# A change to a kernel

A Trainium2 kernel in raw Bass. Each change is traced through the code before it is run; then its result is given, and at the end why.

## The inputs

From the reference program:

~~~python
D_MODEL = 1024
BATCH = 1
SEQ = 256
DEPTH = 2
HEAD_DIM = 64
BLOCK_Q = 128
ROPE_THETA = 10000.0
LN_EPS = 1e-5
N_SB_HEADS = D_MODEL // (2 * HEAD_DIM)
N_DSA_HEADS = D_MODEL // (2 * HEAD_DIM)
N_IDX_HEADS = 4
IDX_DIM = 64
DSA_TOPK_MAX = 256
N_DIFF_HEADS = D_MODEL // (2 * HEAD_DIM)
DIFF_DIM = HEAD_DIM
D_FF = ((-(-8 * D_MODEL // 3)) + 255) // 256 * 256
SB_W = N_SB_HEADS * HEAD_DIM
DSA_W = N_DSA_HEADS * HEAD_DIM
EVEN_SPLITS = (SB_W, SB_W, SB_W, DSA_W, HEAD_DIM, HEAD_DIM, N_IDX_HEADS * IDX_DIM, IDX_DIM, N_IDX_HEADS)
EVEN_IN = sum(EVEN_SPLITS)
EVEN_OUT = SB_W + DSA_W
DIFF_W = N_DIFF_HEADS * 2 * DIFF_DIM
N_EVEN = (DEPTH + 1) // 2
N_ODD = DEPTH // 2
ALPHA = (2 * DEPTH) ** 0.25
BETA = (8 * DEPTH) ** -0.25
F32 = jnp.float32
DEPTH_2 = 1
N_META = 16
HGRN_HEADS = 8
HGRN_EXPAND = 128
HGRN_FDIM = HGRN_HEADS * HGRN_EXPAND
HGRN_VDIM = D_MODEL
HGRN_HEAD_V = HGRN_VDIM // HGRN_HEADS
CONV_DIM = D_MODEL
CONV_WIDTH = 3
D_FF_2 = 2816
FFN_CONV_WIDTH = 3
def setup_inputs(seed=0):
    out = dict(first_inputs(seed))
    for name, value in second_inputs(seed + 1).items():
        if name != "x":
            out[name + "_2"] = value
    return out
def setup_inputs(seed=0):
    import zlib
    import numpy as np
    out = dict(_drawn_inputs(seed))
    spreads = {}
    factors = {'lam_q1': 187.456,
     'lam_k1': 36.576,
     'lam_q2': 8.0,
     'lam_k2': 8.0,
     'subln_g': 8.0,
     'lb_param_2': 8.0,
     'attn_norm_w_2': 2.86,
     'hgrn_norm_w_2': 31.603,
     'ffn_norm_w_2': 13.736,
     'ffn_conv_b_2': 20.764,
     'final_norm_w_2': 21.499}
    for name, (base, spread) in spreads.items():
        noise = np.random.default_rng([zlib.crc32(name.encode()), seed]).standard_normal(out[name].shape)
        drawn = base * np.exp(spread * noise) if base else spread * noise
        out[name] = jnp.asarray(drawn.astype(out[name].dtype))
    for name, factor in factors.items():
        out[name] = (out[name] * factor).astype(out[name].dtype)
    return out
~~~

## The kernel

This version passes the check below. Parts that the changes do not touch are left out, as marked.

~~~python
from contextlib import ExitStack
import math
import numpy as np
import concourse.bass as bass
from concourse import mybir
ACT = mybir.ActivationFunctionType
ALU = mybir.AluOpType
AX = mybir.AxisListType
F32 = mybir.dt.float32
F32R = mybir.dt.float32r
I32 = mybir.dt.int32
U32 = mybir.dt.uint32
D = 1024
S = 256
M0 = 16
L2 = M0 + S
LC = L2 + 2
FF = 2816
KD = 8
KF = 22
ALPHA = 4.0 ** 0.25
LAMBDA_INIT = 0.8 - 0.6 * math.exp(-0.3)
EPS1 = 1e-5
EPS2 = 1e-6
NEG = -3.0e38
TOPK = 64
IDX_SCALE = 0.125
BIG = -1.0e30
MAGIC = 1.5 * 2.0 ** 23
TWO_PI = 2.0 * math.pi
# ... lines 31 to 33 left out
SET_EXP = "natural_log_exp_and_others"
SET_SILU = "silu_and_others"
SET_SIG = "sigmoid_and_others"
TOK = slice(M0, L2)
TILES = (slice(0, 128), slice(128, 384))
K_ID, K_INV, K_SGN, K_ONE, K_TRI, K_LM, K_OWN, K_MSB, K_MC, K_END = 0, 128, 129, 130, 162, 290, 370, 402, 530, 658
V_BM, V_LMG, V_LMB, V_LFG, V_LFB, V_SUB, V_HG, V_C = 0, 96, 112, 128, 144, 160, 161, 162
V_LB, V_AN, V_CW, V_FN, V_FCW, V_FCB, V_END = 170, 186, 194, 218, 226, 292, 314
FIRST_MODS = 8
BY_VECTOR = {18, 19, *range(22, 38), 46, 47}
MODS = [(0, ch, s) for s in range(4) for ch in (1, 0)] + [(0, ch, s) for ch in (2, 4, 3, 5) for s in range(4)]
MODS += [(1, ch, s) for ch in (1, 0, 2, 4, 3, 5) for s in range(4)]
def constants():
# ... lines 47 to 56 left out
    c[:, K_OWN:K_OWN + 32] = np.tile(np.eye(32), (4, 1))
# ... lines 58 to 62 left out
    def __init__(self, handle):
        self.handle, self.n, self.due = handle, 0, {0: 0.0}
def due(*marks):
    return max(counter.due[n] for counter, n in marks)
def cols(ap):
    n = 1
    for s in ap.shape[1:]:
        n *= s
    return n
def psum(ap):
    return "PSUM" in str(ap.space).upper()
def columns(*scalars):
    return sum(isinstance(s, bass.AP) for s in scalars)
class Engine:
    LAG, WAKE = 0.13, 0.0
    def __init__(self, engine, handle):
        self.e, self.done, self.clock, self.last, self.mark = engine, Counter(handle), 0.0, None, None
    def wait_ge(self, counter, n):
        if n > 0:
            self.e.wait_ge(counter.handle, n)
            if counter.due[n] + self.WAKE > self.clock:
                self.clock = counter.due[n] + self.WAKE
        return self
    def queued(self, instruction, length):
        self.last, self.mark = instruction, None
        self.clock += length
        return self
    def inc(self, counter=None):
        if self.mark is None:
            counter = counter or self.done
            counter.n += 1
            counter.due[counter.n] = self.clock + self.LAG
            self.last.then_inc(counter.handle, 1)
            self.mark = counter, counter.n
        assert counter is None or counter is self.mark[0]
        return self.mark
    def settle(self):
        return self.wait_ge(*self.inc())
class Tensor(Engine):
    LAG, WAKE = 0.17, 0.07
    def mm(self, out, lhsT, rhs, start, stop, pos=None):
        kw = {} if pos is None else {"tile_position": pos}
        length = cols(out) / 2400.0 + 0.0015 if rhs.dtype == F32R else max(cols(out), cols(lhsT)) / (1200.0 if lhsT.shape[0] == 64 else 600.0) + 0.003
        return self.queued(self.e.matmul(out, lhsT, rhs, start=start, stop=stop, skip_group_check=True, **kw), length if pos is None else max(length * cols(lhsT) / 128, 0.048))
    def tr(self, out, in_, ident):
        return self.queued(self.e.transpose(out, in_, ident), 0.115)
class Scalar(Engine):
    def act(self, out, in_, func, bias=0.0, scale=1.0, accum=None):
        kw = {} if accum is None else {"accum_out": accum}
        if func != ACT.Copy:
            kw["bias"] = bias
        length = (0.05 if psum(in_) else 0.09) + cols(in_) / 1200.0 + 0.093 * (columns(bias, scale) + (accum is not None))
        return self.queued(self.e.activation(out, in_, func, scale=scale, **kw), length)
    def table(self, name):
        self.clock += 1.28
        self.e.preload_act_table_set(name)
class Vector(Engine):
    RATE, FAST = 960.0, 1920.0
    def one(self, out, in_):
        return 0.07 + cols(out) / (self.RATE if psum(in_) else self.FAST)
    def copy(self, out, in_):
        return self.queued(self.e.tensor_copy(out, in_), self.one(out, in_))
    def memset(self, ap, value):
        return self.queued(self.e.memset(ap, value), 0.01 + cols(ap) / self.FAST)
    def tt(self, out, a, b, op):
        return self.queued(self.e.tensor_tensor(out, a, b, op), 0.07 + cols(out) / self.RATE)
    def ts(self, out, a, s1, op0, s2=None, op1=None):
        length = self.one(out, a) + 0.06 * columns(s1, s2)
        if s2 is None:
            return self.queued(self.e.tensor_scalar(out, a, s1, None, op0), length)
        return self.queued(self.e.tensor_scalar(out, a, s1, s2, op0, op1), length)
    def stt(self, out, a, s, b, op0, op1):
        return self.queued(self.e.scalar_tensor_tensor(out, a, s, b, op0, op1), 0.07 + cols(out) / self.RATE + 0.06 * columns(s))
    def red(self, out, in_, op, negate=False):
        return self.queued(self.e.tensor_reduce(out, in_, AX.X, op, negate=negate), 0.07 + cols(in_) / self.RATE)
    def recip(self, out, in_):
        return self.queued(self.e.reciprocal(out, in_), 0.07 + cols(out) / self.RATE)
    def max8(self, out, in_):
        return self.queued(self.e.max(out, in_), 0.07 + cols(in_) / self.RATE)
    def strike(self, out, best, in_, value):
        return self.queued(self.e.match_replace(out, best, in_, value), 0.07 + cols(in_) / self.RATE)
    def where(self, out, mask, data):
        return self.queued(self.e.copy_predicated(out, mask, data), 0.07 + cols(out) / self.RATE)
class Loader(Vector):
    RATE, FAST = 410.0, 1100.0
    end = 0.0
    def dma(self, out, in_, counter):
        Loader.end = max(Loader.end, self.clock + 0.9) + out.shape[0] * cols(out) * 4 / 360.0e3
        counter.n += 16
        counter.due[counter.n] = Loader.end + 0.95
        self.e.dma_start(out, in_).then_inc(counter.handle, 16)
        return counter, counter.n
    def causal(self, ap):
        return self.queued(self.e.affine_select(ap, ap, [[-1, 128]], ALU.is_ge, NEG, 0, 1), 0.3)
class Track:
    def __init__(self, bits):
        self.bits, self.at, self.over = bits, 0.0, False
    def go(self, now):
        while not self.over and self.at <= now:
            at = next(self.bits, "over")
            if at == "over":
                self.over = True
            elif at is None:
                return
            else:
                self.at = at
class Plan:
    def __init__(self):
        self.slots, self.halves = [], []
    def slot(self, w, n0, n, k0=0, k=KD):
        self.slots.append((w.rearrange("(k p) n -> p k n", p=128)[:, k0:k0 + k, n0:n0 + n], k, n))
        return len(self.slots) - 1
    def use(self, *pairs):
        self.halves += pairs
    def whole(self, *slots):
        for s in slots:
            self.use((s, 0), (s, 1))
    def together(self, *slots):
        self.use(*[(s, h) for h in (0, 1) for s in slots])
def plan_weights(D_):
    p = Plan()
    W = D_["w_in_even"][0]
# ... lines 185 to 193 left out
    def out_small(w, order):
        s = [p.slot(w, 256 * g, 256) for g in range(4)]
        a, b = order
        p.use(*[(s[g], h) for g in range(3) for h in (a, b)], (s[3], 0), (s[3], 1))
        return s
    def ffn(l):
        gate, up = [], []
        for s in range(KF // 2):
            gate.append(p.slot(D_["w_gate"][l], 256 * s, 256))
            up.append(p.slot(D_["w_up"][l], 256 * s, 256))
            p.together(gate[s], up[s])
        down = [[p.slot(D_["w_down"][l], 256 * j, 256, k0, k) for k0, k in ((0, 8), (8, 8), (16, 6))] for j in range(4)]
        for d in down:
            p.whole(*d)
        return gate, up, down
    p.even_out = out_small(D_["w_out_even"][0], (0, 1))
    p.ffn0 = ffn(0)
    W = D_["w_in_odd"][0]
# ... lines 212 to 217 left out
    W = D_["w_in_2"][0]
# ... lines 219 to 245 left out
RAW, UNITS = 3, 8
def allocate(nc, ctx):
    m = Memory()
    def sb(name, shape, dt=F32, c=ctx):
        return c.enter_context(nc.sbuf_tensor(name, shape, dt))[:]
# ... lines 251 to 256 left out
    m.CST = sb("CST", [128, K_MSB])
# ... lines 258 to 328 left out
    m.ps = [ctx.enter_context(nc.psum_tensor(f"ps{i}", [128, 512], F32))[:] for i in range(8)]
# ... lines 330 to 334 left out
def diag(ps):
    return ps.rearrange("p (b n) -> p b n", n=256)[:, :, 0:128]
def bc(ap, n):
    return ap.unsqueeze(1).to_broadcast([ap.shape[0], n, ap.shape[1]])
def pair(ap):
    return ap.rearrange("p (b n) -> p b n", b=2)
class Kernel:
    pass
def turn(k, idle=False):
    now = k.pe.clock
    for t in list(k.tracks):
        t.go(now)
        if t.over:
            k.tracks.remove(t)
    weights_ahead(k)
    needed = k.mods_queued < k.mods_soon
    if needed and k.quiet < 3 and not k.sums_first or idle and not k.summing and (needed or k.mods_queued not in BY_VECTOR):
        k.mods.go(now)
def pace(k, when):
    for _ in range(20000):
        at = when()
        if at is not None and at <= k.pe.clock:
            return
        before = k.pe.clock
        turn(k, True)
        if k.pe.clock == before:
            k.pe.clock += 0.05
    raise RuntimeError("the queues wait for each other")
def start(k, bits, first=False):
    t = Track(bits)
    k.tracks.insert(0 if first else len(k.tracks), t)
    return t
def free(k, *banks):
    return all(k.bank[b].n == k.uses[b] for b in banks)
def read_out(k, *banks):
    return due(*((k.bank[b], k.uses[b]) for b in banks))
def emptied(k, *banks):
    while not free(k, *banks):
        yield None
    yield read_out(k, *banks)
    if not free(k, *banks):
        yield from emptied(k, *banks)
def fill(k, *banks):
    assert free(k, *banks)
    for b in banks:
        k.pe.wait_ge(k.bank[b], k.uses[b])
        k.uses[b] += 1
def fill_next(k, *banks):
    pace(k, lambda: read_out(k, *banks) if free(k, *banks) else None)
    fill(k, *banks)
def step(k, slot):
    return 4 if k.plan.slots[slot][1] > 2 else 1
def load_slot(k):
    n = k.loads
    src, rows, width = k.plan.slots[n]
    r = n % RAW
    if n >= RAW:
        k.sp.wait_ge(*k.low[k.plan.last_half[n - RAW]])
    k.sp.dma(k.m.raw[r][:, 0:rows * width].rearrange("p (k n) -> p k n", k=rows), src, k.raw_in[r])
    k.loads += 1
def half_parts(k, n):
    m = k.m
    slot, h = k.plan.halves[n]
    _, rows, width = k.plan.slots[slot]
    k0 = h * step(k, slot)
    kk = min(rows, k0 + step(k, slot)) - k0
    return m.raw[slot % RAW][:, k0 * width:(k0 + kk) * width], m.hi[n % UNITS][:, 0:kk * width], m.lo[n % UNITS][:, 0:kk * width]
def split_high(k):
    n = len(k.high)
    slot, _ = k.plan.halves[n]
    raw, hi, _ = half_parts(k, n)
    k.act.wait_ge(k.raw_in[slot % RAW], 16 * (slot // RAW + 1))
    if n >= UNITS:
        k.act.wait_ge(*k.multiplied[n - UNITS])
    k.high[n] = k.act.act(hi, raw, ACT.Copy).inc()
def split_low(k):
    n = len(k.low)
    raw, hi, lo = half_parts(k, n)
    k.low[n] = k.dve.wait_ge(*k.high[n]).tt(lo, raw, hi.bitcast(F32), ALU.subtract).inc()
def weights_ahead(k):
# ... lines 415 to 418 left out
    while len(k.low) < len(k.high) and due(k.high[len(k.low)]) <= max(now, k.dve.clock) + 0.1:
        split_low(k)
    while len(k.high) < len(plan.halves):
        n = len(k.high)
# ... lines 423 to 430 left out
        if k.quiet and n - k.begun >= 4 - k.quiet:
            return
        split_high(k)
def spare(k):
    while len(k.low) - k.begun < (3, 3, 2, 1)[2 if k.hold and not k.quiet else k.quiet]:
        yield None
def half_of(k, slot, h):
    n = k.plan.number[slot, h]
    pace(k, lambda: due(k.high[n], k.low[n]) if n in k.low else None)
    k.begun = max(k.begun, n + 1)
    _, rows, width = k.plan.slots[slot]
    kk = min(rows, (h + 1) * step(k, slot)) - h * step(k, slot)
    view = lambda a: a[n % UNITS][:, 0:kk * width].rearrange("p (k n) -> p k n", k=kk)
    return n, view(k.m.hi), view(k.m.lo)
def multiply(k, jobs, ks, x, x0, xs, x_low, first, last, fresh=False, spent=(0, 1), read=None):
    pe = k.pe
    for n, i in enumerate(ks):
        pace(k, lambda: due(x_low[x0 + i]) if x_low[x0 + i] else None)
        if fresh:
            pe.wait_ge(*x_low[x0 + i])
# ... lines 451 to 472 left out
def blocks(k, banks, slot, xs, fresh=False):
    m = k.m
    n = xs.stop - xs.start
    shared = len(banks) == 1
    fill_next(k, *banks)
    jobs = [(m.ps[banks[0]][:, i * n:i * n + n] if shared else m.ps[banks[i]][:, 0:n], slot, slice(i * 128, i * 128 + 128), i == 0 or not shared) for i in range(2)]
    return multiply(k, jobs, range(KD), (m.hH, m.hL), 0, xs, k.h_low, True, True, fresh)
def rows(k, b, slot):
# ... lines 481 to 488 left out
                pe.wait_ge(*k.high[number])
            pe.mm(o, m.hH[:, i, xs], hi[:, i % 4, :], i == 0 and r == 0, False)
            pe.mm(o, m.hL[:, i, xs], hi[:, i % 4, :], False, False)
            if r == 0 and i % 4 == 0:
                pe.wait_ge(*k.low[number])
            pe.mm(o, m.hH[:, i, xs], lo[:, i % 4, :], False, i == KD - 1)
            turn(k)
        if i % 4 == 3:
            k.multiplied[number] = pe.inc()
    return pe.inc()
def keep_clock(k, n):
    ones = k.m.ones.rearrange("p a n -> p (a n)")
    for _ in range(n):
        k.pe.mm(k.m.ps[0][:, 0:256], ones[:, 0:128], ones[:, 0:256], True, True)
def begin(k):
    pe, act, dve, pool, sp, m, D_ = k.pe, k.act, k.dve, k.pool, k.sp, k.m, k.D
    RV = m.RV
    vec = lambda a: a.rearrange("l (r p) -> (l r) p", p=128)
    k.rows_in = k.meta_in = k.rope_tables = None
    rows_ = [(2, 16 * i, vec(D_[n])) for i, n in enumerate(("ln_mix_g", "ln_mix_b", "ln_ffn_g", "ln_ffn_b"))]
    rows_ += [(2, 64, D_["subln_g"]), (2, 65, D_["hgrn_norm_w_2"])]
    rows_ += [(3, 0, vec(D_["lb_param_2"])), (3, 16, vec(D_["attn_norm_w_2"])),
              (3, 24, D_["conv_w_2"].rearrange("o l (r p) -> (o l r) p", p=128)), (3, 48, vec(D_["ffn_norm_w_2"]))]
    rows_ += [(4, 0, D_["ffn_conv_w_2"].rearrange("o l (r p) -> (o l r) p", p=128)), (4, 66, vec(D_["ffn_conv_b_2"]))]
    rows_ += [(5, i, D_[n]) for i, n in enumerate(("lam_q1", "lam_k1", "lam_q2", "lam_k2"))]
    c_in = k.act_dma.dma(RV[0:8, 0, :], vec(D_["c"]), k.into["c"])
    ident_in = k.act_dma.dma(m.CST[:, 0:K_TRI], D_["cst"][:, 0:K_TRI], k.into["ident"])
    bm_in = k.act_dma.dma(RV[0:96, 1, :], vec(D_["b_mod"]), k.into["bm"])
    k.first_loads = list("mmxwwmmwwmmwwmmww")
    load_first(k)
    x_in = sp.dma(m.XR, D_["x"].rearrange("b (t p) d -> p (b t) d", p=128), k.into["x"])
    k.first_loads.pop(0)
    load_first(k)
    sp.dma(m.CST[:, K_TRI:K_MSB], D_["cst"][:, K_TRI:K_MSB], k.into["cst"])
    cst_in = sp.dma(m.MSK, D_["cst"][:, K_MSB:K_END], k.into["cst"])
    ident = m.CST[:, K_ID:K_ID + 128]
    dve.memset(m.ones[:, 0, :], 1.0 / D)
    dve.memset(m.ones[:, 1, :], 1.0 / 512)
    dve.memset(m.ones[:, 2, :], 1.0 / 128)
    dve.memset(m.ones[:, 3, :], -1.0)
    dve.memset(m.eps[:, 0:1], EPS1)
    k.ones_done = dve.memset(m.eps[:, 1:2], EPS2).inc()
    act.table(SET_SILU)
    fill(k, 4, 5, 6)
    pe.wait_ge(*k.ones_done)
    keep_clock(k, 1)
    c_turned = pe.wait_ge(*c_in).wait_ge(*ident_in).tr(m.ps[4][:, 0:8], RV[0:8, 0, :], ident[0:8, 0:8]).inc()
    silu = act.wait_ge(*c_turned).act(m.ST[:, 0:8], m.ps[4][:, 0:8], ACT.Silu).inc()
    k.silu_c = dve.wait_ge(*silu).copy(m.SC32, m.ST[:, 0:8].unsqueeze(2).to_broadcast([128, KD, 32])).inc()
    keep_clock(k, 3)
    bm_turned = pe.wait_ge(*bm_in).tr(m.ps[5][:, 0:96], RV[0:96, 1, :], ident[0:96, 0:96]).inc()
    bm = dve.wait_ge(*bm_turned).copy(m.V[:, 0:96], m.ps[5][:, 0:96]).inc()
    keep_clock(k, 5)
    dve.settle()
    for l in range(2):
        for ch in (1, 4):
            v = m.V[:, l * 48 + ch * 8:l * 48 + ch * 8 + 16]
            dve.ts(v, v, 1.0, ALU.add)
    k.b_mod = dve.inc()
    def late_loads():
        while 3 not in k.mod_loaded:
            yield None
        yield due(k.mod_loaded[3])
        pos_in = pool.wait_ge(*k.mod_loaded[3]).dma(m.PI, D_["positions"].to_broadcast([128, S]), k.into["pos"])
        start(k, rope_tables(pos_in))
        while 5 not in k.mod_loaded:
            yield None
        yield due(k.mod_loaded[5])
        k.meta_in = pool.wait_ge(*k.mod_loaded[5]).dma(m.MTR, D_["meta_tokens_2"], k.into["meta"])
        for g, r, src in rows_:
            rows_in = pool.dma(RV[r:r + src.shape[0], g, 0:src.shape[1]], src, k.into["rows"])
        k.rows_in = rows_in
    def rope_tables(pos_in):
        ang, turns, r = m.ANG
        inv, sgn = m.CST[:, K_INV:K_INV + 1], m.CST[:, K_SGN:K_SGN + 1]
        sine = None
        yield due(pos_in)
        dve.wait_ge(*pos_in).wait_ge(*ident_in).copy(ang, m.PI).settle().ts(ang, ang, inv, ALU.mult)
        for out, turn_ in ((m.SIN, 0.0), (m.COS, 0.25)):
            yield dve.clock
# ... lines 569 to 575 left out
            yield dve.clock
            dve.settle().stt(r, turns, -C2, r, ALU.mult, ALU.add).settle().stt(r, turns, -C3, r, ALU.mult, ALU.add)
            yield dve.clock
            dve.settle().ts(r, r, turn_ * TWO_PI, ALU.add, 3.1415925, ALU.min)
            angle = dve.settle().ts(r, r, -3.1415925, ALU.max).inc()
            yield due(angle)
            sine = act.wait_ge(*angle).act(out, r, ACT.Sin, scale=sgn if out is m.SIN else 1.0).inc()
        k.rope_tables = sine
    pace(k, lambda: due(x_in))
    pace(k, lambda: 0.0 if MODS[1] in k.mod else None)
    pe.wait_ge(*x_in)
    k.x_cols = [None] * KD
    def transpose(j2, b):
        for i in range(2):
            for t in range(2):
                at = i * S + t * 128
                pe.tr(m.ps[b][:, at:at + 128], m.XR[:, t, (2 * j2 + i) * 128:(2 * j2 + i + 1) * 128], ident)
        return pe.inc()
    def x_columns(j2, b):
        turned = transpose(j2, b)
        k.x_cols[2 * j2] = k.x_cols[2 * j2 + 1] = act.wait_ge(*turned).act(m.LT[:, 512 * j2:512 * j2 + 512], m.ps[b], ACT.Copy).inc(k.bank[b])
        return turned
    pe.wait_ge(*silu)
    x_columns(0, 4)
    modulated(k, 0)
    modulated(k, 1)
    pe.wait_ge(*bm)
    x_columns(1, 5)
    x_columns(2, 6)
    fill(k, 4)
    turned = x_columns(3, 4)
    turn(k)
    def centred():
        yield k.pe.clock + 40.0
        mean = m.ST[:, 56:58]
        dve.wait_ge(*x_in).red(mean, m.XR, ALU.add).settle().ts(mean, mean, 1.0 / D, ALU.mult).settle()
        dve.wait_ge(*turned)
        for t in range(2):
            less = dve.ts(m.XR[:, t, :], m.XR[:, t, :], mean[:, t:t + 1], ALU.subtract).inc()
        while not k.q:
            yield None
        for j2 in range(4):
            b = 4 + j2 % 2
            yield from emptied(k, b)
            fill(k, b)
            pe.wait_ge(*less)
            columns_ = transpose(j2, b)
            yield due(columns_)
            X = m.XA[:, 2 * j2:2 * j2 + 2, M0:]
            k.x[2 * j2] = k.x[2 * j2 + 1] = act.wait_ge(*columns_).act(X, pair(m.ps[b]), ACT.Copy, scale=ALPHA).inc(k.bank[b])
    k.q = {}
    start(k, late_loads())
    start(k, centred())
    def masks():
        yield due(cst_in)
        dve.wait_ge(*cst_in).copy(m.idR, ident).copy(m.msbR, m.MSK[:, 0:128])
        k.masks = dve.copy(m.mcR, m.MSK[:, 128:256]).inc()
    start(k, masks())
def vectors(k, lane):
    pe, act, dve, m = k.pe, k.act, k.dve, k.m
    ident = m.CST[:, K_ID:K_ID + 128]
    b0, b1 = 4 + 2 * lane, 5 + 2 * lane
    p0, p1 = m.ps[b0], m.ps[b1]
    while k.rows_in is None:
        yield None
    yield due(k.rows_in, k.meta_in)
    yield from emptied(k, b0, b1)
    fill(k, b0, b1)
    pe.wait_ge(*k.rows_in)
    for g, n, at in ((2, 66, V_LMG), (3, 56, V_LB), (4, 88, V_FCW)):
        pe.tr(p0[:, at:at + n], m.RV[0:n, g, :], ident[0:n, 0:n])
    rows_turned = pe.tr(p0[0:64, 320:324], m.RV[0:4, 5, 0:64], ident[0:4, 0:4]).inc()
    pe.wait_ge(*k.meta_in)
    for j in range(KD):
        pe.tr(p1[:, j * M0:(j + 1) * M0], m.MTR[:, j * 128:(j + 1) * 128], ident[0:M0, 0:M0])
    meta_turned = pe.inc()
    yield due(meta_turned)
# ... lines 653 to 679 left out
def load_mod(k):
    n = k.mod_loads
    l, ch, s = MODS[n]
    src = k.D["w_mod"][l].rearrange("(k p) n -> p k n", p=128)
    if n < FIRST_MODS:
        src = src[:, :, ch * D + s * 256:ch * D + s * 256 + 256]
    else:
# ... lines 687 to 689 left out
    if n >= len(k.m.MW):
        k.sp.wait_ge(*k.mod_sums[n - 2 if n >= FIRST_MODS else b])
    k.mod_loaded[n] = k.sp.dma(k.m.MW[b].rearrange("p (k n) -> p k n", k=src.shape[1]), src, k.mod_in[b])
    k.mod_loads += 1
def modulation(k):
    def bank_of(n):
        while MODS[n] not in k.mod:
            yield None
        yield due(k.mod[MODS[n]])
    for n, (l, ch, s) in enumerate(MODS):
        b = n if n < len(k.m.MW) else n % 2
        yield due(k.mod_loaded[n], k.silu_c)
        if n < FIRST_MODS:
            if n > 1:
                yield from bank_of(n - 2)
            first_mod(k, n, b)
            start(k, quarter_chunk(k, n), True)
            continue
        if s % 2 == 0:
            yield from bank_of(n - 1)
        if n in BY_VECTOR:
            yield from vector_mod(k, n, b)
        else:
            tensor_mod(k, n, b)
            if s % 2:
                yield from half_chunk(k, n, k.mod_sums[n])
        k.mods_queued += 1
def load_first(k):
    while k.first_loads:
        n = k.mod_loads if k.first_loads[0] == "m" else k.loads
        if k.first_loads[0] == "m" and (n < len(k.m.MW) or n % 2 in k.mod_sums):
            load_mod(k)
        elif k.first_loads[0] == "w" and (n < RAW or k.plan.last_half[n - RAW] in k.low):
            load_slot(k)
        else:
            return
        k.first_loads.pop(0)
def more_mods(k):
    if k.mod_loads < len(MODS):
        load_mod(k)
def first_mod(k, n, b):
    pe, m = k.pe, k.m
    ps = m.ps[(3, 7)[n % 2]]
    pe.wait_ge(*k.mod_loaded[n])
    if n == 0:
        pe.wait_ge(*k.silu_c)
    elif n > 1:
        pe.wait_ge(*k.mod[MODS[n - 2]])
    for i in range(4):
        for g in range(4):
            c = g // 2 * 4 + i
            at = 256 * c + g % 2 * 128
            pe.mm(ps[32 * g:32 * g + 32, 0:128], m.SC32[:, c, :], m.MW[b][:, at:at + 128], i == 0, i == 3, pos=(0, 32 * g))
    k.mod_sums[n] = pe.inc()
    if n < 2:
        keep_clock(k, 2 - n)
    if k.first_loads:
        load_first(k)
    elif n >= FIRST_MODS - 2:
        more_mods(k)
    k.mods_queued += 1
def quarter_chunk(k, n):
    pe, dve, m = k.pe, k.dve, k.m
    l, ch, s = MODS[n]
    ps, at = m.ps[(3, 7)[n % 2]], 128 * (n % 2)
    yield due(k.mod_sums[n])
    row = dve.wait_ge(*k.mod_sums[n]).copy(m.MR[:, at:at + 128], ps[:, 0:128]).inc()
    yield due(row)
    k.turned = pe.wait_ge(*row).tr(ps[:, 128:256], m.MR[:, at:at + 128], m.CST[:, K_ID:K_ID + 128]).inc()
    yield due(k.turned)
    c0 = l * 48 + ch * 8 + 2 * s
    dve.wait_ge(*k.turned)
    if n == 0:
        dve.wait_ge(*k.b_mod)
    mod = m.MOD[:, c0:c0 + 2]
    dve.red(mod, ps[:, 128:256].rearrange("p (h j n) -> p j h n", j=2, n=32)[:, :, :, 0], ALU.add)
    k.mod[l, ch, s] = dve.settle().tt(mod, mod, m.V[:, V_BM + c0:V_BM + c0 + 2], ALU.add).inc()
def tensor_mod(k, n, b):
    pe, m = k.pe, k.m
    s = MODS[n][2]
    pe.wait_ge(*k.mod_loaded[n])
    if s % 2 == 0:
        pe.wait_ge(*k.mod[MODS[n - 1]])
    for i in range(4):
        for g in range(4):
            at = 512 * i + 128 * g
            pe.mm(m.ps[3][32 * g:32 * g + 32, 0:128], m.SC32[:, s % 2 * 4 + i, :], m.MW[b][:, at:at + 128], s % 2 == i == 0, s % 2 == 1 and i == 3, pos=(0, 32 * g))
    k.mod_sums[n] = pe.inc()
    more_mods(k)
def vector_mod(k, n, b):
    pe, dve, m = k.pe, k.dve, k.m
    l, ch, s = MODS[n]
    dve.wait_ge(*k.mod_loaded[n])
    for i in range(4):
        c = s % 2 * 4 + i
        w, by = m.MW[b][:, 512 * i:512 * i + 512], m.SC32[:, c, 0:1]
        if c == 0:
            dve.wait_ge(*k.turned).ts(m.MR, w, by, ALU.mult)
        else:
            dve.settle().stt(m.MR, w, by, m.MR, ALU.mult, ALU.add)
        if i == 3:
            k.mod_sums[n] = dve.inc()
        yield dve.clock - 0.5
        yield from spare(k)
    more_mods(k)
    if s % 2:
        yield due(k.mod_sums[n])
        pe.wait_ge(*k.mod_sums[n])
        for g in range(4):
            sums = pe.mm(m.ps[3][32 * g:32 * g + 32, 0:128], m.CST[:, K_ONE:K_ONE + 32], m.MR[:, 128 * g:128 * g + 128], True, True, pos=(0, 32 * g)).inc()
        yield from half_chunk(k, n, sums)
def half_chunk(k, n, sums):
    pe, dve, m = k.pe, k.dve, k.m
    l, ch, s = MODS[n]
    yield due(sums)
    row = dve.wait_ge(*sums).copy(m.MR[:, 0:128], m.ps[3][:, 0:128]).inc()
    yield due(row)
    k.turned = pe.wait_ge(*row).tr(m.ps[3][:, 128:256], m.MR[:, 0:128], m.CST[:, K_ID:K_ID + 128]).inc()
    yield due(k.turned)
    c0 = l * 48 + ch * 8 + s // 2 * 4
    k.mod[l, ch, s] = dve.wait_ge(*k.turned).tt(m.MOD[:, c0:c0 + 4], m.ps[3][:, 128:256:32], m.V[:, V_BM + c0:V_BM + c0 + 4], ALU.add).inc()
def mod_columns(k, l, ch, j=0, n=8):
    c0 = l * 48 + ch * 8 + j
    return k.m.MOD[:, c0:c0 + n]
def modulated(k, j):
    act, dve, m = k.act, k.dve, k.m
    t = m.LT[:, 256 * j:256 * j + 256]
    scale, shift = (0, 1, j // 2), (0, 0, j // 2)
    pace(k, lambda: due(k.mod[scale], k.mod[shift]) if scale in k.mod and shift in k.mod else None)
    x = dve.wait_ge(*k.x_cols[j]).wait_ge(*k.mod[scale]).wait_ge(*k.mod[shift]).ts(t, t, mod_columns(k, 0, 1, j, 1), ALU.mult, mod_columns(k, 0, 0, j, 1), ALU.add).inc()
    hi = act.wait_ge(*x).act(m.hH[:, j, TOK], t, ACT.Copy).inc()
    k.h_low[j] = dve.wait_ge(*hi).tt(m.hL[:, j, TOK], t, m.hH[:, j, TOK].bitcast(F32), ALU.subtract).inc()
def even(k):
    m, P = k.m, k.plan
    h = (m.hH, m.hL)
    k.rope_jobs, k.roped = [], {}
    banks = (0, 1, 2, 4, 5, 6)
    widths = (128, 128, 128, 68) + (128,) * 8
    y = [None] * 6
    for s in range(4):
        if s > 0:
            modulated(k, 2 * s)
            modulated(k, 2 * s + 1)
        jobs = []
        for i, w in enumerate(widths):
            bank, n, wide = banks[i // 2], i % 2, i >= 4
            at = 128 * (i - 4 * wide)
            jobs.append((m.ps[bank][0:w, n * S:n * S + S], P.even_first[s][wide], slice(at, at + w), n == 0))
        if s == 0:
            fill_next(k, 0, 1)
            keep_clock(k, 1)
            multiply(k, jobs[:4], (0, 1), h, 0, TOK, k.h_low, True, False, True)
            fill_next(k, *banks[2:])
            multiply(k, jobs[4:], (0, 1), h, 0, TOK, k.h_low, True, False)
        elif s < 3:
            multiply(k, jobs, (0, 1), h, 2 * s, TOK, k.h_low, False, False, True)
        else:
            y[0] = y[1] = multiply(k, jobs[:4], (0, 1), h, 2 * s, TOK, k.h_low, False, True, True)
            start(k, keys(k, y[:2]))
            y[2:] = [multiply(k, jobs[4:], (0, 1), h, 2 * s, TOK, k.h_low, False, True)] * 4
    pace(k, lambda: due(k.rope_tables) if k.rope_tables else None)
    k.mods_soon = 8
    k.act.table(SET_EXP)
    k.k_, k.v, k.scored, k.chosen = {}, {}, None, None
    start(k, ropes(k, 4))
    start(k, index(k))
    start(k, by_act(k, y[3], 4, m.QS[:, 2:4, :], 0.125, k.q, 1))
    start(k, by_dve(k, y[5], 6, m.KS[:, 2:4, :], k.k_, 1))
    start(k, by_act(k, y[2], 2, m.QS[:, 0:2, :], 0.125, k.q, 0))
    start(k, by_dve(k, y[4], 5, m.KS[:, 0:2, :], k.k_, 0))
    start(k, vectors(k, 1))
    jobs = [lambda k, lane, c=c: stick(k, lane, c) for c in range(4)] + [lambda k, lane, c=c: dsa(k, lane, c) for c in range(4)]
    for i in range(2):
        start(k, lane_of(k, i, jobs))
    rest = P.even_rest
    start(k, by_dve(k, rows(k, 2, rest[0]), 2, m.VS[:, :, 0:256], k.v, 0))
    k.mods_soon = 10
    start(k, by_act(k, rows(k, 1, rest[1]), 1, m.VS[:, :, 256:512], 1.0, k.v, 1))
    k.mods_soon = 14
    for i, b in enumerate((0, 2)):
        if i:
            k.mods_soon = 18
        k.rope_jobs.append((blocks(k, (b,), rest[2 + i], TOK), b, m.RD[:, 4 + 2 * i:6 + 2 * i, :], 0.125, 2 + i))
def by_act(k, y, b, out, scale, result, key):
    yield due(y)
    result[key] = k.act.wait_ge(*y).act(out, pair(k.m.ps[b]), ACT.Copy, scale=scale).inc(k.bank[b])
def by_dve(k, y, b, out, result, key):
    yield due(y)
    result[key] = k.dve.wait_ge(*y).copy(out, pair(k.m.ps[b])).inc(k.bank[b])
def lane_of(k, i, jobs):
    while jobs:
        yield from jobs.pop(0)(k, i)
def keys(k, y):
    pe, act, dve, m = k.pe, k.act, k.dve, k.m
# ... lines 884 to 898 left out
    pe.wait_ge(*below)
    for i, (n, at) in enumerate(((64, 0), (4, 128))):
        for r in range(2):
            pe.tr(ps[:, at + r * n:at + r * n + n], low[i][64:64 + n, r * 128:r * 128 + 128], m.CST[64:64 + n, K_ID + 64:K_ID + 64 + n])
    turned = pe.inc()
    yield due(turned)
    dve.wait_ge(*turned).copy(m.VD, ps[:, 0:128].rearrange("p (r n) -> p r n", r=2))
    k.v_dsa = dve.ts(m.WIX, ps[:, 128:136].rearrange("p (r n) -> p r n", r=2), 0.5, ALU.mult).inc(k.bank[0])
def ropes(k, n):
# ... lines 908 to 910 left out
    for i in range(n):
# ... lines 912 to 927 left out
        yield due(swapped)
        dve.settle().wait_ge(*swapped).wait_ge(*k.rope_tables).tt(out, out, bc(m.COS, 2), ALU.mult)
        dve.tt(pair(tmp), pair(tmp), bc(m.SIN, 2), ALU.mult)
        done = dve.settle().tt(out, out, pair(tmp), ALU.add).inc()
        k.roped[key] = done
def index(k):
    pe, act, dve, pool, m = k.pe, k.act, k.dve, k.pool, k.m
    while 1 not in k.roped or k.vectors is None:
        yield None
    yield due(k.roped[1])
    yield from emptied(k, 4, 5, 6, 7)
    pe.wait_ge(*k.roped[1])
    logits, relu = [None] * 4, [None] * 4
    for hd in range(4):
        pb, ps = hd % 2 * 64, m.ps[4 + hd]
        qi, ki = m.RD[pb:pb + 64, 1 + hd // 2, :], m.RD[pb:pb + 64, 3, :]
        fill(k, 4 + hd)
        pe.mm(ps[:, 0:128], qi[:, 0:128], ki[:, 0:128], True, True)
        logits[hd] = pe.mm(ps[:, 128:384], qi[:, 128:256], ki, False, True).inc()
# ... lines 947 to 950 left out
    for hd in range(4):
        yield due(relu[hd])
        dve.wait_ge(*relu[hd])
        if hd:
            dve.settle()
        for n, sl in enumerate(TILES):
            r, w = m.t4[hd][:, sl], m.WIX[:, n, hd:hd + 1]
            if hd == 0:
# ... lines 959 to 968 left out
    for r in range(TOPK // 8):
        out = m.CUR[r % 2]
        for n, sl in enumerate(TILES):
            dve.max8(m.M8[:, n, :], cur[:, sl])
        dve.settle()
        for n, sl in enumerate(TILES):
            dve.strike(out[:, sl], m.M8[:, n, :], cur[:, sl], NEG)
        cur = out
# ... lines 977 to 980 left out
def stick(k, lane, c):
    pe, act, dve, m = k.pe, k.act, k.dve, k.m
    tri, none = m.CST[:, K_TRI:K_TRI + 128], m.ones[:, 3, :]
    b0, b1 = banks = (4 + 2 * lane, 5 + 2 * lane)
    while c // 2 not in k.q or c // 2 not in k.k_ or k.scored is None:
        yield None
    yield due(k.q[c // 2], k.k_[c // 2])
    yield from emptied(k, b0, b1)
    scores, soft, plus, sums, weights = ([None] * 2 for _ in range(5))
    ps = [m.ps[b] for b in banks]
    a, o = (m.t4[2 * lane][:, 0:384], m.t4[2 * lane + 1][:, 0:384]), (m.l4[2 * lane][:, 0:384], m.l4[2 * lane + 1][:, 0:384])
    pe.wait_ge(*k.q[c // 2]).wait_ge(*k.k_[c // 2]).wait_ge(*k.masks)
    act.wait_ge(*k.scored)
    fill(k, b0, b1)
    for i in range(2):
        p = slice(64 * i, 64 * i + 64)
# ... lines 997 to 1017 left out
    pe.wait_ge(*weights[1]).wait_ge(*k.v[c // 2])
    for r, (ks, qs) in enumerate(((slice(0, 256), slice(0, 256)), (slice(256, 384), slice(128, 256)))):
        for i in range(2):
            v = m.VS[:, r, 64 * (2 * c + i):64 * (2 * c + i) + 64]
            pe.mm(ps[0][64 * i:64 * i + 64, qs], v, a[i][:, ks], r == 0, r == 1)
    yield from heads_out(k, b0, c, pe.inc())
def heads_out(k, b, c, out):
    act, dve, m = k.act, k.dve, k.m
    while k.vectors is None or k.x[KD - 1] is None:
        yield None
    yield due(out)
    hi = act.wait_ge(*out).wait_ge(*k.vectors).wait_ge(*k.x[KD - 1]).act(m.oH[:, c, :], m.ps[b][:, 0:S], ACT.Copy).inc()
    yield due(hi)
    k.o_low[c] = dve.wait_ge(*hi).tt(m.oL[:, c, :], m.ps[b][:, 0:S], m.oH[:, c, :].bitcast(F32), ALU.subtract).inc(k.bank[b])
def dsa(k, lane, c):
    pe, act, dve, m = k.pe, k.act, k.dve, k.m
    ident = m.CST[:, K_ID:K_ID + 128]
    b0, b1 = banks = (4 + 2 * lane, 5 + 2 * lane)
    while 2 + c // 2 not in k.roped or k.chosen is None:
        yield None
    yield due(k.roped[2 + c // 2], k.chosen)
    yield from emptied(k, b0, b1)
    ps = [m.ps[b] for b in banks]
    s, pt = (m.t4[2 * lane], m.t4[2 * lane + 1]), (m.l4[2 * lane], m.l4[2 * lane + 1])
    scores, sums, scaled, turned, weights = ([None] * 2 for _ in range(5))
    st = m.ST[:, 16 + 8 * lane:24 + 8 * lane]
    pe.wait_ge(*k.roped[2 + c // 2]).wait_ge(*k.v_dsa).wait_ge(*k.chosen).wait_ge(*k.masks)
    fill(k, b0, b1)
    for i in range(2):
        p = slice(64 * i, 64 * i + 64)
# ... lines 1048 to 1052 left out
    for i in range(2):
        yield due(scores[i])
        dve.wait_ge(*scores[i])
        for n, sl in enumerate(TILES):
            most = dve.red(st[:, 2 * i + n:2 * i + n + 1], ps[i][:, sl], ALU.max, negate=True).inc()
        yield due(most)
# ... lines 1059 to 1072 left out
        turned[i] = pe.inc()
# ... lines 1074 to 1150 left out
    ident = m.CST[:, K_ID:K_ID + 128]
    j = h // 2
    b = 4 + lane
    while (0, j) not in k.roped or (1, j) not in k.roped or not k.normed:
# ... lines 1155 to 1193 left out
    turned = pe.inc()
    while j not in k.v:
# ... lines 1196 to 1222 left out
    turned = pe.inc()
# ... lines 1224 to 1227 left out
def layer_norm(k, where, l, chunk, g, b, to=None, x=None, freed=None, early=True):
    pe, act, dve, pool, m = k.pe, k.act, k.dve, k.pool, k.m
    LT = [m.LT[:, 256 * i:256 * i + 256] for i in range(9)]
# ... lines 1231 to 1239 left out
    T = lambda i: m.T[:, i, TOK]
    X = lambda i: m.XA[:, i, TOK]
# ... lines 1242 to 1246 left out
    def maps():
# ... lines 1248 to 1253 left out
        else:
# ... lines 1255 to 1257 left out
            yield due(k.mod[l2, ch, 3], k.vectors)
            dve.wait_ge(*k.mod[l2, ch, 3]).wait_ge(*k.vectors)
            dve.tt(hs, g, mod_columns(k, l2, ch + 1), ALU.mult)
            dve.tt(hb, b, mod_columns(k, l2, ch + 1), ALU.mult)
# ... lines 1262 to 1301 left out
    while (l, chunk, 3) not in k.mod:
        yield None
    dve.wait_ge(*k.mod[l, chunk, 3])
    if to is None:
        dve.memset(k.mean_row[:, 0:M0], 0.0)
        dve.memset(k.rstd_row[:, 0:M0], 1.0)
    def residual(j):
        bank, c0 = where[j]
        last = where[j + 1:j + 2] != [(bank, S)]
        td[j] = dve.wait_ge(*k.y[j]).wait_ge(*k.x[j]).stt(T(j), m.ps[bank][:, c0:c0 + S], gate[:, j:j + 1], X(j), ALU.mult, ALU.add).inc(k.bank[bank] if last else None)
    def arrived(j):
        while j not in k.y:
            yield None
        yield due(k.y[j])
    def square(j):
        squared[j] = act.wait_ge(*td[j]).act(sq[j], T(j), ACT.Square).inc()
# ... lines 1318 to 1356 left out
    def less_mean(*blocks_):
        for i in blocks_:
            e[i] = dve.tt(T(i), T(i), ms, ALU.subtract).inc()
# ... lines 1360 to 1367 left out
    while early and None in k.x_low[0:4]:
# ... lines 1369 to 1371 left out
    while early and None in k.x_low:
# ... lines 1373 to 1424 left out
FRESH = (2, 4, 5, 0)
def fresh(k, slots):
    m = k.m
    fill_next(k, *FRESH)
    jobs = [(m.ps[FRESH[2 * i + n]][:, 0:S + 2], slot, slice(n * 128, n * 128 + 128), True) for i, slot in enumerate(slots) for n in range(2)]
    return multiply(k, jobs, range(KD), (m.hH, m.hL), 0, slice(M0 - 2, L2), k.x_low, True, True, True, (0, 1), k.x_read)
# ... lines 1431 to 1454 left out
    before = k.mods_soon
# ... lines 1456 to 1466 left out
def gated(k, s, banks, y):
# ... lines 1468 to 1486 left out
    if s == 0:
# ... lines 1488 to 1490 left out
        yield due(silu)
        dve.wait_ge(*silu)
        for n in range(2):
            u = dve.stt(half[n], f[2 + n], c[2 + n], half[n], ALU.add, ALU.mult).inc()
    else:
        silu = act.act(sg, m.ps[banks[0]], ACT.Silu).inc(k.bank[banks[0]])
        yield due(silu)
        u = dve.wait_ge(*silu).tt(sg, sg, m.ps[banks[1]], ALU.mult).inc(k.bank[banks[1]])
    yield due(u)
    uh, ul = m.uH[:, 2 * s:2 * s + 2, :], m.uL[:, 2 * s:2 * s + 2, :]
# ... lines 1501 to 1514 left out
        sq, X = m.T[:, j, 0:n], m.XA[:, j, n0:]
# ... lines 1516 to 1552 left out
def hybrid(k):
# ... lines 1554 to 1562 left out
    def forget(j, b, y):
        while k.mean is None:
            yield None
        yield due(y, k.mean)
        f, c = parts(j)
        dve.wait_ge(*y).wait_ge(*k.mean).copy(c, m.ps[b][:, L2:LC]).settle()
        products[j] = dve.stt(f, k.mean_row, c[:, 0:1], m.ps[b][:, 0:L2], ALU.mult, ALU.add).inc(k.bank[b])
    def gates():
        while None in k.h_low or None in products:
# ... lines 1572 to 1588 left out
    VC = m.LT[0:M0, 704:1728]
    ident = m.CST[:, K_ID:K_ID + 128]
# ... lines 1591 to 1601 left out
        turned = pe.tr(p2[0:M0, 256:384], m.T[:, j, 256:272], ident).inc()
# ... lines 1603 to 1606 left out
    def query(j, b, y):
        while None in k.f:
            yield None
        yield due(y)
        if j == 0:
            act.table(SET_SILU)
        k.q[j] = act.wait_ge(*y).act(m.Q[:, j, 14:], m.ps[b][:, 0:L2 - 14], ACT.Silu).inc(k.bank[b])
        if j == KD - 1:
            act.table(SET_EXP)
    order = iter([(0, 2), (1, 4)] * 2 + [(0, 3), (1, 2)] * 14)
    def project(slot, n0, evacuate, s, fresh=False):
        banks = next(order)
        y = blocks(k, banks, slot, slice(n0, L2), fresh)
        for i in range(2):
            start(k, evacuate(2 * s + i, banks[i], y))
# ... lines 1622 to 1640 left out
    def cgate(j, b, y):
        yield due(y)
        while j >= 4 and conv[j - 4] is None:
            yield None
        act.wait_ge(*y)
        if j >= 4:
            act.wait_ge(*conv[j - 4])
        gated_[j] = act.act(m.S2[j % 4][:, 0:260], m.ps[b][:, 0:260], ACT.Copy).inc(k.bank[b])
    def xconv(j, b, y):
        while gated_[j] is None:
            yield None
        yield due(y, gated_[j])
        c, Y = m.S2[j % 4][:, 0:260], m.YB[:, j, :]
        cx = dve.wait_ge(*gated_[j]).wait_ge(*y).tt(c, c, m.ps[b][:, 0:260], ALU.mult).inc(k.bank[b])
        yield due(cx)
        tap = act.wait_ge(*cx).act(Y, c[:, 0:258], ACT.Copy, scale=col(V_CW, j)).inc()
        yield due(tap)
        dve.wait_ge(*tap).stt(Y, c[:, 1:259], col(V_CW + 8, j), Y, ALU.mult, ALU.add)
        conv[j] = dve.settle().stt(Y, c[:, 2:260], col(V_CW + 16, j), Y, ALU.mult, ALU.add).inc()
    def bgate(j, b, y):
        while conv[j] is None:
            yield None
        yield due(y, conv[j])
        Y = m.YB[:, j, :]
        yb[j] = dve.wait_ge(*y).wait_ge(*conv[j]).tt(Y, Y, m.ps[b][:, 0:258], ALU.mult).inc(k.bank[b])
# ... lines 1666 to 1668 left out
    OT = m.T[:, :, 14:]
# ... lines 1670 to 1672 left out
        while None in yb or not all(t.over for t in lanes):
# ... lines 1674 to 1686 left out
        while None in ya:
# ... lines 1688 to 1710 left out
        both = dve.settle().tt(r, r, OT[:, j, :], ALU.add).inc()
# ... lines 1712 to 1722 left out
def recur(k, lane, VC):
    pe, act, dve, m = k.pe, k.act, k.dve, k.m
    ident = m.CST[:, K_ID:K_ID + 128]
    hs = slice(4 * lane, 4 * lane + 4)
    Q, K, F, W = m.Q[:, hs, :], m.K[:, hs, :], m.F[:, hs, :], m.W[lane]
    X = (m.LT[:, 1856:2400], m.LB[:, 0:544])[lane].rearrange("p (h n) -> p h n", h=4)
    CC = m.LT[0:M0, 1728 + 64 * lane:1792 + 64 * lane].rearrange("p (h n) -> p h n", h=4)
    SQ = [m.LB[:, at:at + 258] for at in (544 + 516 * lane, 802 + 516 * lane)]
    A = m.T[:, 4 * lane, 0:256].rearrange("p (g n) -> p g n", g=8)
# ... lines 1732 to 1734 left out
    while None in k.q[hs] or None in k.k_[hs] or k.v[4 * lane] is None:
# ... lines 1736 to 1847 left out
    for h in range(4):
        j = 4 * lane + h
        V = m.VAB[:, :, j * 128:j * 128 + 128]
# ... lines 1851 to 1874 left out
def hybrid_out(k):
# ... lines 1876 to 1882 left out
    def residual(j, b, y):
        yield due(y)
        X = m.XA[:, j, 14:]
        k.x_new[j] = dve.wait_ge(*y).wait_ge(*k.x[j]).tt(X, X, m.ps[b][:, xs], ALU.add).inc(k.bank[b])
# ... lines 1887 to 1903 left out
def ffn2(k):
    pe, act, dve, sp, m, D_, P = k.pe, k.act, k.dve, k.sp, k.m, k.D, k.plan
    fnw_in = sp.wait_ge(*k.out2).dma(m.FNW, D_["final_norm_w_2"].rearrange("(o n) -> o n", o=1).to_broadcast([128, D]), k.into["fnw"])
    HR = m.T.rearrange("p j n -> p (j n)")[:, 0:2 * D].rearrange("p (r n) -> p r n", r=2)
    residual = {}
    def by_rows():
        while None in k.h_low:
# ... lines 1911 to 1922 left out
    def convolved(s, banks, y):
# ... lines 1924 to 1958 left out
        yield due(conv)
        silu = act.wait_ge(*conv).act(c, c, ACT.Silu).inc()
        yield due(silu)
        dve.wait_ge(*silu)
        if s == 0:
            dve.tt(pair(c), pair(c), bc(r[:, 2:S + 2], 2), ALU.mult).settle()
# ... lines 1965 to 1988 left out
    bank = {(0, 0): 3, (0, 512): 4, (1, 0): 5, (1, 512): 6, (1, 768): 7}
# ... lines 1990 to 2011 left out
    for r in range(2):
# ... lines 2013 to 2029 left out
        by_dve = dve.wait_ge(*scale).ts(rows_[:, 0:768], rows_[:, 0:768], rstd, ALU.mult).inc()
        stored = sp.wait_ge(*by_dve).wait_ge(*by_act).dma(k.out[0, r * 128:r * 128 + 128, :], rows_, k.stored)
    sp.wait_ge(*stored)
def program(nc, args, out):
    with ExitStack() as ctx:
# ... lines 2035 to 2037 left out
        sem = lambda name: ctx.enter_context(nc.semaphore(name))
        k.pe, k.act, k.dve = Tensor(nc.tensor, sem("pe_done")), Scalar(nc.scalar, sem("act_done")), Vector(nc.vector, sem("dve_done"))
        k.pool, k.sp = Loader(nc.gpsimd, sem("pool_done")), Loader(nc.sync, None)
        k.act_dma = Loader(nc.scalar, None)
        k.raw_in = [Counter(sem(f"raw{i}_in")) for i in range(RAW)]
        k.mod_in = [Counter(sem(f"mod{i}_in")) for i in range(6)]
        k.into = {n: Counter(sem(n + "_in")) for n in ("c", "ident", "cst", "bm", "x", "rows", "pos", "meta", "fnw")}
        k.stored = Counter(sem("stored"))
        k.bank, k.uses = [Counter(sem(f"bank{i}_read")) for i in range(8)], [0] * 8
# ... lines 2047 to 2049 left out
        k.mod_loaded, k.mod_sums, k.mod, k.vectors, k.normed = {}, {}, {}, None, []
        k.x, k.h_low, k.o_low = ([None] * KD for _ in range(3))
        Loader.end = 0.0
        P = k.plan
# ... lines 2054 to 2057 left out
        def norm(where, l, chunk, at_g, at_b, *rest, **more):
            k.y = {}
            return layer_norm(k, where, l, chunk, g(at_g, l), g(at_b, l), *rest, **more)
# ... lines 2061 to 2080 left out
_INS = ['x', 'c', 'positions', 'w_mod', 'b_mod', 'w_in_even', 'w_out_even', 'w_in_odd', 'lam_q1', 'lam_k1', 'lam_q2', 'lam_k2',
# ... lines 2082 to 2084 left out
_OUTS = [((1, 256, 1024), 'float32')]
def kernel(**inputs):
# ... lines 2087 to 2095 left out
    for name in _INS + ["cst"]:
        a = arrays[f"in_{name}_dram"]
        args[name] = nc.dram_tensor(f"in_{name}_dram", a.shape, _mybir.dt.from_np(a.dtype), kind="ExternalInput").ap()
    shape, dtype = _OUTS[0]
    out = nc.dram_tensor("out_0_dram", shape, _mybir.dt.from_np(_np.dtype(dtype)), kind="ExternalOutput").ap()
# ... lines 2101 to 2104 left out
~~~

## The check

Each version is built for the chip and then run in the instruction-level simulator with its race detector on. The run must end, and the outputs must be finite and agree with the reference within bounds. A version can fail by a data race, a semaphore race, a deadlock, NaN or inf, wrong values, a read of memory that it has not written, or a refusal by the build. The simulator fills memory that was never written with NaN and refuses most reads of bytes that still belong to an earlier tile.

## Change 1, to the kernel above

~~~diff
--- before.py
+++ after.py
@@ -504,7 +504,7 @@
     pe, act, dve, pool, sp, m, D_ = k.pe, k.act, k.dve, k.pool, k.sp, k.m, k.D
     RV = m.RV
     vec = lambda a: a.rearrange("l (r p) -> (l r) p", p=128)
-    k.rows_in = k.meta_in = k.rope_tables = None
+    k.rows_in = k.meta_in = k.rope_tables = k.b_mod = None
     rows_ = [(2, 16 * i, vec(D_[n])) for i, n in enumerate(("ln_mix_g", "ln_mix_b", "ln_ffn_g", "ln_ffn_b"))]
     rows_ += [(2, 64, D_["subln_g"]), (2, 65, D_["hgrn_norm_w_2"])]
     rows_ += [(3, 0, vec(D_["lb_param_2"])), (3, 16, vec(D_["attn_norm_w_2"])),
@@ -512,7 +512,7 @@
     rows_ += [(4, 0, D_["ffn_conv_w_2"].rearrange("o l (r p) -> (o l r) p", p=128)), (4, 66, vec(D_["ffn_conv_b_2"]))]
     rows_ += [(5, i, D_[n]) for i, n in enumerate(("lam_q1", "lam_k1", "lam_q2", "lam_k2"))]
     c_in = k.act_dma.dma(RV[0:8, 0, :], vec(D_["c"]), k.into["c"])
-    ident_in = k.act_dma.dma(m.CST[:, 0:K_TRI], D_["cst"][:, 0:K_TRI], k.into["ident"])
+    ident_in = sp.dma(m.CST[:, 0:K_TRI], D_["cst"][:, 0:K_TRI], k.into["ident"])
     bm_in = k.act_dma.dma(RV[0:96, 1, :], vec(D_["b_mod"]), k.into["bm"])
     k.first_loads = list("mmxwwmmwwmmwwmmww")
     load_first(k)
@@ -536,9 +536,9 @@
     silu = act.wait_ge(*c_turned).act(m.ST[:, 0:8], m.ps[4][:, 0:8], ACT.Silu).inc()
     k.silu_c = dve.wait_ge(*silu).copy(m.SC32, m.ST[:, 0:8].unsqueeze(2).to_broadcast([128, KD, 32])).inc()
     keep_clock(k, 3)
+    pace(k, lambda: 0.0 if 0 in k.mod_sums else None)
     bm_turned = pe.wait_ge(*bm_in).tr(m.ps[5][:, 0:96], RV[0:96, 1, :], ident[0:96, 0:96]).inc()
     bm = dve.wait_ge(*bm_turned).copy(m.V[:, 0:96], m.ps[5][:, 0:96]).inc()
-    keep_clock(k, 5)
     dve.settle()
     for l in range(2):
         for ch in (1, 4):
@@ -591,19 +591,20 @@
                 at = i * S + t * 128
                 pe.tr(m.ps[b][:, at:at + 128], m.XR[:, t, (2 * j2 + i) * 128:(2 * j2 + i + 1) * 128], ident)
         return pe.inc()
-    def x_columns(j2, b):
-        turned = transpose(j2, b)
+    def x_columns(j2, b, turned):
         k.x_cols[2 * j2] = k.x_cols[2 * j2 + 1] = act.wait_ge(*turned).act(m.LT[:, 512 * j2:512 * j2 + 512], m.ps[b], ACT.Copy).inc(k.bank[b])
-        return turned
-    pe.wait_ge(*silu)
-    x_columns(0, 4)
+    fill(k, 2)
+    pe.wait_ge(*silu).wait_ge(*bm)
+    turned = [transpose(j2, b) for j2, b in enumerate((4, 5, 6, 2))]
+    x_columns(0, 4, turned[0])
+    split_high(k)
     modulated(k, 0)
     modulated(k, 1)
-    pe.wait_ge(*bm)
-    x_columns(1, 5)
-    x_columns(2, 6)
-    fill(k, 4)
-    turned = x_columns(3, 4)
+    split_low(k)
+    split_high(k)
+    for j2, b in ((1, 5), (2, 6), (3, 2)):
+        x_columns(j2, b, turned[j2])
+    turned = turned[3]
     turn(k)
     def centred():
         yield k.pe.clock + 40.0
@@ -753,6 +754,8 @@
     l, ch, s = MODS[n]
     ps, at = m.ps[(3, 7)[n % 2]], 128 * (n % 2)
     yield due(k.mod_sums[n])
+    while k.b_mod is None:
+        yield None
     row = dve.wait_ge(*k.mod_sums[n]).copy(m.MR[:, at:at + 128], ps[:, 0:128]).inc()
     yield due(row)
     k.turned = pe.wait_ge(*row).tr(ps[:, 128:256], m.MR[:, at:at + 128], m.CST[:, K_ID:K_ID + 128]).inc()
~~~

### Trace

1. The hunks in order.
 - `k.b_mod` starts as None.
 - The load of `CST[:, 0:K_TRI]` moves from the ACT queue to the SP queue, same counter `into["ident"]`.
 - A `pace` until `0 in k.mod_sums` goes before the `bm` transpose into bank 5, and `keep_clock(k, 5)` goes away.
 - `x_columns` takes a ready ticket. All four x transposes come first, into banks 4, 5, 6, 2, after `fill(k, 2)`. The second `fill(k, 4)` goes. Two `split_high` and one `split_low` are called by hand.
 - `quarter_chunk` yields None while `k.b_mod` is None.

2. Does anyone read the identity before it lands? PE's first use is `pe.wait_ge(*c_in).wait_ge(*ident_in).tr(m.ps[4]...)`, and PE's later transposes follow that wait. `rope_tables` waits `ident_in` itself. `masks` copies `ident` on DVE with only `cst_in` waited, but DVE had waited on `silu`, which waited on `c_turned`, which waited on `ident_in`. The order is carried by semaphores. The `ident` counter has one DMA of 16, and its bytes are disjoint from `K_TRI:K_MSB`. The Trainium skill's DMA page says a full count of 16 means the data landed on either queue. Closed.

3. Can the new `pace` run with what exists? `turn` runs the tracks (none yet), `weights_ahead` (partly left out), and `k.mods.go`. `modulation` yields `due(k.mod_loaded[0], k.silu_c)`. Load 0 was queued by the first `load_first`, and `silu_c` is set two lines above. When PE's modelled clock passes it, `first_mod` queues the sums after `pe.wait_ge(*k.mod_loaded[0])` and `silu_c`. Load 0 is first of the mod loads on SP and waits on nothing, so PE cannot stick there. `first_mod` then calls `load_first`, whose head is `w` with n = 3, and `last_half[0]` is not in `low` unless a split has run, so it returns. Both outcomes are legal.

4. Could `quarter_chunk(0)` meet a missing `b_mod`? It now yields until `k.b_mod` is set, and from `pace` to `k.b_mod = dve.inc()` there is no other turn, so it resumes later. In `begin` the next pace turns it. No circular wait: setting `b_mod` needs `bm_in`, a DMA that waits on nothing, and instructions queued earlier.

5. Tracks are inserted at the front, so could chunk 1 run before chunk 0 and read `V` with no `b_mod` wait? Each mod load is 128·2048·4 = 1 MiB, about 2.9 µs in the model, so `first_mod(1)` comes well after chunk 0 resumes. Even reversed, chunk 1 does `dve.settle()` before reading `V`. That wait is on `dve.done` at a value higher than `b_mod`'s, which needs every earlier increment, including `b_mod`'s. `MR` halves 0:128 and 128:256 and banks 3 and 7 stay apart. No hazard.

6. PSUM for the x transposes. Bank 4 held `c` turned, read by the SiLU, and `pe.wait_ge(*silu)` precedes. Bank 5 held the b_mod rows, read by `bm`, and the moved `.wait_ge(*bm)` precedes. Bank 6 and bank 2 have no earlier accessor: sums use 3 and 7, `keep_clock` uses 0. Each ACT copy waits its own `turned[j2]` and reads a whole bank that no later one of these four transpose sets targets. Each transpose set covers 4 × 128 = 512 columns, one bank.

7. Bank counts. After `fill(k, 4, 5, 6)` and `fill(k, 2)`: uses are 1, 1, 1, 1. The copies increment `bank[4]`, `[5]`, `[6]`, `[2]` once each, so n = 1 everywhere. In `even`, `fill_next(k, 2, 4, 5, 6)` sees n equal to uses, and PE waits for 1 on each. Bank 4 formerly stood at 2, but counts are read through `k.uses`, never as constants in the printed lines. `centred` goes through `emptied` on 4 and 5. Matches.

8. Does `XR` get overwritten early? `centred` does `dve.wait_ge(*turned)`, and `turned = turned[3]` is the last of PE's four increments, so it covers all sixteen transposes. The closure reads that rebound name only when the track runs, after the rebinding. `ts` on `XR` also follows `settle` of its own reduction.

9. Hand-called splits: can `split_high` or `split_low` hit a missing key? Queue order is m0, m1, x, w0, w1, then two mods, w2. x is 1 MiB and comes before the weights, so at the end of `pace(due(x_in))` slot 0 has not arrived in the model; the gate in `weights_ahead` is left out. `load_slot` has run for slots 0 to 2, so `raw_in[...]` due entries exist for n = 0 and 1, and 1 < UNITS. Then `modulated(k, 0)` and `modulated(k, 1)` pace on `k.mod` of `MODS[0]` and `MODS[1]`. PE has advanced 16 × 0.115 = 1.84 µs since they were in `k.mod`, beyond the remaining DVE time. So no turn intervenes, `len(low) < len(high)`, and `split_low` finds its ticket.

10. Do these splits form a cycle? ACT: copy of bank 4, split 0 (waits `raw_in`), two `hH` copies (wait DVE), split 1, three x copies. DVE: `ts` 0 (waits the bank 4 copy), subtraction, the same for 1, then `split_low` (waits split 0, already earlier on ACT). Slots 0 and 1 sit on SP behind m0, m1 and x, none of which waits. `ts` waits on `k.mod`, which needs PE sums and transposes queued before the x transposes and DVE work queued earlier. Every edge points back.

11. `split_low` waits on its high ticket, so `hi` is complete before the subtraction. For WAR on the units, n < 8 means first use. The raw slot is reused only through `k.low[last_half]`. Whether `hi` or `lo` overlays another buffer is in the left-out allocation; nothing printed shows it.

12. Removing `keep_clock(k, 5)` removes only unread matmuls into bank 0 and no wait. `modulated` for columns 2 and up waits on `k.x_cols[j]`, set by the remaining three copies, and those precede `even`.

13. Weighing: no race, cycle or unwritten read follows from the printed lines. The riskiest moved access is the x transpose into bank 5 over the b_mod rows, closed by `.wait_ge(*bm)`. Next are the hand-called splits, which rest partly on the hidden gate of `weights_ahead`. The forecast is that the version passes.

Verdict before the run: it passes the check (chance of passing: 87 in 100).

### Result

The version failed with a data race.

~~~text
PsumBankConflict: PSUM bank conflict (core 0): PE WRITE(ps3) and the earlier DVE READ(ps3) both use PSUM bank 3, partitions 0-31, and nothing orders them: the earlier instruction is DVE instruction #76 and engine PE is only synchronized with DVE instructions through #75.
Prior Instruction I-712 : DVE TensorReduce wait:S[pe_done]>=26 out=[dt.float32@MOD_set+14:[[96, 128], [1, 2]]] in=[dt.float32@ps3_set+128:[[512, 128], [32, 2], [64, 2]]] op=AluOpType.add axis=AxisListType.X negate=False  update:S[dve_done]++1
Current Instruction I-809 :  PE Matmult wait:S[dve_done]>=62 out=[dt.float32@ps3_set:[[512, 32], [1, 128]]] in=[dt.float32@MW0_set:[[2048, 128], [1, 128]], dt.float32@SC32_set:[[256, 128], [1, 32]]] start_tensor_calc=True stop_tensor_calc=False tile_size=(128, 32) tile_position=(0, 0) 
~~~

## Trying a fix

The earlier access is DVE #76, the reduce of `quarter_chunk` into `MOD` column 14: c0 = 8 + 6, so `MODS[6]`, read from bank 3. The PE write takes `MW0`, starts a sum and waits `dve_done` >= 62: the first matmul of `tensor_mod(8)`. That waits only on `k.mod[MODS[7]]`, whose chunk used bank 7, and so takes chunk 7 to follow chunk 6 on DVE. Tracks enter at the front, so two ready together run 7 first; its last instruction is then #75. Step 5 of the trace weighed such a reversal only for chunks 0 and 1. The new `pace` and grouped transposes likely shifted the modelled clock into this order. The repair must supply the wait on `MODS[6]` at the bank's next writer, after its ticket exists, leaving the new schedule alone.

~~~diff
--- before.py
+++ after.py
@@ -709,4 +709,6 @@
         if s % 2 == 0:
             yield from bank_of(n - 1)
+            if n == FIRST_MODS:
+                yield from bank_of(n - 2)
         if n in BY_VECTOR:
             yield from vector_mod(k, n, b)
@@ -774,4 +776,6 @@
     if s % 2 == 0:
         pe.wait_ge(*k.mod[MODS[n - 1]])
+        if n == FIRST_MODS:
+            pe.wait_ge(*k.mod[MODS[n - 2]])
     for i in range(4):
         for g in range(4):
~~~

The write to bank 3 now waits for chunk 6's final add, which follows its reduce, in either order of the tracks. `bank_of(n - 2)` holds the queueing until that ticket exists, so everything chunk 6 needs from PE is already ahead and no cycle arises. Later chunks leave tickets only for odd s, so the condition on `FIRST_MODS` avoids a missing key. The remaining risk is a later fault in left-out lines under the shifted schedule; a pass is more likely. Chance of passing: 85 in 100.

The patched version passed the check.

The run confirms that ordering `tensor_mod` at n = 8 behind chunk 6 closes the conflict; the version was not run on a chip. The fault is cured, and PE may now wait there for chunk 6. The route through the modelled clock remains a guess at left-out lines. "Tracks enter at the front" holds only where `first` is passed. Holding chunk 7's final `tt` until `MODS[6]` is in `k.mod` should also serve, though that was not run.

## Why change 1 failed

The deciding rule is the Trainium skill's PSUM rule: a TensorE write and a VectorE read in one bank and quadrant collide even at different columns, here 0:128 against 128:256. A chip would be harmed if they overlap, with error 1004 and wrong reads. The chip was not run. Before the change only the modelled schedule protected these lines, by issuing chunk 6's reduction before chunk 7's add, or before other VectorE work that PE had already waited for.

The trace in hindsight. Step 5 stopped short: what it says of chunks 0 and 1 holds, but not for every pair. It asked "could chunk 1 run before chunk 0", saw that tracks go in front, and tested reversal only for that pair: against `b_mod`, the `MR` halves and the two banks. "Even reversed" was never tested on the last pair, 6 and 7, whose successor is `tensor_mod`. Step 6's list of banks covers the x transposes only, and no step visited the handover at `FIRST_MODS`. Step 13's "no race, cycle or unwritten read follows from the printed lines" is therefore false: the missing edge stands in the printed `tensor_mod`. Its forecast of a pass was false with it.

The contrast was in view: `first_mod` waits on `MODS[n - 2]`, the same bank's previous chunk, while `tensor_mod` at n = 8 waited on the other bank's. The 2.9 µs load gap gives no protection once PE's modelled clock has passed both loads and, for chunks 6 and 7, the tickets of chunks 4 and 5, since one `k.mods.go(now)` can then queue both sums. The exact new interleaving was hard to compute by hand, but the missing edge, which the patched version supplies, was visible.

To carry over. When a change shifts the modelled clock that orders generated tracks, list each reused PSUM bank's last reader and the next writer's wait, above all where a two-bank rotation hands over to a single bank. A wait on the other bank's chunk covers the reader if the reader is issued before the awaited instruction on the same engine; if that order can turn round, fix the order or let another wait order the writer after the reader.
